# A change to a kernel

A Trainium2 kernel in raw Bass. Each change is traced through the code before it is run; then its result is given, and at the end why.

## The inputs

From the reference program:

~~~python
D_MODEL = 1024
BATCH = 1
SEQ = 512
DEPTH = 2
HEAD_DIM = 64
PLE_DIM = 256
GRID_W = 64
ROPE_THETA = 10000.0
RMS_EPS = 1e-6
D_FF = 2816
A_HEADS = 12
A_KV_HEADS = 4
A_GROUP = A_HEADS // A_KV_HEADS
A_RADIUS = 128
B_PAIRS = ((128, 1), (512, 4), (2048, 16))
B_SLOTS = 4
B_HEADS = B_SLOTS * len(B_PAIRS)
C_HEADS = D_MODEL // HEAD_DIM
NA_KH = 8
NA_KW = 16
A_Q = A_HEADS * HEAD_DIM
A_KV = A_KV_HEADS * HEAD_DIM
B_W = B_HEADS * HEAD_DIM
AB_IN = A_Q + 2 * A_KV + 3 * B_W
AB_OUT = A_Q + B_SLOTS * HEAD_DIM
C_IN = 3 * C_HEADS * HEAD_DIM
C_OUT = C_HEADS * HEAD_DIM
N_EVEN = (DEPTH + 1) // 2
N_ODD = DEPTH // 2
NEG_INF = -1e30
DEPTH_2 = 1
EPS = 1e-6
D_MIX = D_MODEL
HG_HEADS = 4
HG_DK = 128
HG_DV = 128
HG_WIDTH = HG_HEADS * HG_DV
HG_CHUNK = 64
NSA_HEADS = 8
NSA_KV_GROUPS = 2
NSA_HD = 64
NSA_WIDTH = NSA_HEADS * NSA_HD
NSA_KV = NSA_KV_GROUPS * NSA_HD
CMP_BLOCK = 32
CMP_STRIDE = 16
CMP_HIDDEN = 256
SEL_BLOCK = 64
N_SEL = 16
WINDOW = 512
Q_BLOCK = 128
TOP_K = 8
def setup_inputs(seed=0):
    out = dict(first_inputs(seed))
    for name, value in second_inputs(seed + 1).items():
        if name != "x":
            out[name + "_2"] = value
    return out
def setup_inputs(seed=0):
    import zlib
    import numpy as np
    out = dict(_drawn_inputs(seed))
    spreads = {}
    factors = {'sink_a': 56.32,
     'norm1_g_2': 2.969,
     'hg_norm_g_2': 16.467,
     'cmp_pos_k_2': 8.0,
     'cmp_b1_k_2': 60.97,
     'cmp_pos_v_2': 14.085,
     'cmp_b1_v_2': 64.0,
     'final_g_2': 7.93,
     'norm2_g_2': 4.7,
     'router_bias_2': 3.366}
    for name, (base, spread) in spreads.items():
        noise = np.random.default_rng([zlib.crc32(name.encode()), seed]).standard_normal(out[name].shape)
        drawn = base * np.exp(spread * noise) if base else spread * noise
        out[name] = __import__('jax').numpy.asarray(drawn.astype(out[name].dtype))
    for name, factor in factors.items():
        out[name] = (out[name] * factor).astype(out[name].dtype)
    return out
~~~

## The kernel

This version passes the check below. Parts that the changes do not touch are left out, as marked.

~~~python
from contextlib import ExitStack, contextmanager
import numpy as np
import concourse.bass as bass
from concourse import mybir
ALU = mybir.AluOpType
ACT = mybir.ActivationFunctionType
AX = mybir.AxisListType
F32 = mybir.dt.float32
F32R = mybir.dt.float32r
I32 = mybir.dt.int32
P = 128
T = 512
TT = T // P
D = 1024
KD = D // P
# ... lines 16 to 22 left out
N_EXP = 64
EXP_H = 256
TOP_K = 8
MAX_BLOCKS = T * TOP_K // P + N_EXP
# ... lines 27 to 34 left out
NORMS = ["ffn1_0", "mix_0", "ffn2_0", "ple_0", "ffn1_1", "mix_1", "ffn2_1", "ple_1", "first", "norm1", "norm2", "final"]
# ... lines 36 to 44 left out
for _l in range(2):
    PHASES += [(f"gu_{_l}_0", 2 * NF), (f"down_{_l}_0", KD * len(DOWN))]
    PHASES += [("in_ab", 20), ("v_ab", 8), ("out_ab", 8)] if _l == 0 else [("in_c", 16), ("v_c", 8), ("out_c", 8)]
    PHASES += [(f"gu_{_l}_1", 2 * NF), (f"down_{_l}_1", KD * len(DOWN)), (f"pg_{_l}", 8), (f"pp_{_l}", 2)]
PHASES += [("in_2", 20), ("tok_2", 8), ("cmp", 8), ("out_2", 8), ("shared", 6)]
WHOLE = ("cmp", "shared")
BASE, CUT = {}, {}
_at = _cut = 0
for _name, _n in PHASES:
    assert _n % 2 == 0
# ... lines 55 to 61 stand in the diff
for _l in range(2):
    for _k in range(2):
        STAGE_PHASES[f"ffn{_k + 1}_{_l}"] = [f"gu_{_l}_{_k}", f"down_{_l}_{_k}"]
    STAGE_PHASES[f"ple_{_l}"] = [f"pg_{_l}", f"pp_{_l}"]
class Chain:
    def __init__(self, eng, sem):
        self.eng, self.sem, self.n, self.turn = eng, sem, 0, None
    def __call__(self, ins):
        ins.then_inc(self.sem, 1)
        self.n += 1
        self.eng.wait_ge(self.sem, self.n if self.turn is None else self.turn + self.n)
# ... lines 73 to 84 left out
def block_kernel(nc, dr, out, stop_at=None):
    with ExitStack() as ctx:
# ... lines 87 to 99 left out
        with ExitStack() as overlay:
            hid_buf = overlay.enter_context(nc.sbuf_tensor("hid", [P, 2 * NF * T], F32R))
# ... lines 102 to 108 left out
        mask = sb("mask", 3072)
# ... lines 110 to 121 left out
        mod = sb("mod", 64)
        ps_t = ctx.enter_context(nc.psum_tensor("ps", [P, 8 * T], F32))
        h, xn, mixed = tiles(h_buf[:, :], T), tiles(xn_buf[:, :], T), tiles(mixed_buf[:, :], T)
        x_hi, x_lo = tiles(x_hi_buf[:, :], T), tiles(x_lo_buf[:, :], T)
        stage, w_hi, w_lo = ([b[:, s * UNIT:(s + 1) * UNIT] for s in range(2)] for b in (stage_buf, w_hi_buf, w_lo_buf))
        hid_hi, hid_lo = tiles(hid_buf[:, 0:NF * T], T), tiles(hid_buf[:, NF * T:2 * NF * T], T)
        p_buf, p_hi, p_lo = big[:, 8 * T:10 * T], hid_buf[:, 10 * T:12 * T], hid_buf[:, 12 * T:14 * T]
        sq, sil, tmp = tiles(sq_buf[:, :], T), tiles(sil_buf[:, :], T), tiles(tmp_buf[:, :], T)
# ... lines 130 to 138 stand in the diff
            a, n = COLS[name]
            return cols[:, a:a + n]
        consts_in = sem("consts_in")
# ... lines 142 to 153 left out
        xn_ready = sem("xn_ready")
        x_hi_ready = sem("x_hi_ready")
# ... lines 156 to 165 left out
        NORM_N = {n: k for k, n in enumerate(NORMS)}
# ... lines 167 to 175 left out
        def plan_a():
            q, kk = tiles(big[:, 0:12 * T], T), tiles(big[:, 12 * T:20 * T], T)
            v = tiles(big[:, 20 * T:20 * T + 4 * D], D)
            units = []
# ... lines 180 to 193 left out
        def plan_b():
            q, kk = tiles(big[:, 0:12 * T], T), tiles(big[:, 12 * T:20 * T], T)
            v = tiles(big[:, 20 * T:20 * T + 4 * D], D)
            units = []
# ... lines 198 to 214 left out
        def plan_c():
            q, kk = tiles(big[:, 0:8 * T], T), tiles(big[:, 8 * T:16 * T], T)
            v = tiles(big[:, 16 * T:16 * T + 4 * D], D)
            units = []
# ... lines 219 to 239 left out
        def plan_n():
# ... lines 241 to 243 left out
            units = []
# ... lines 245 to 260 left out
        for name, units, sc_banks, pt_banks in (("a", plan_a(), (0, 1, 2), (3, 4)), ("b", plan_b(), (0,), (3,)),
                                                ("c", plan_c(), (0, 1, 2), (3, 4)), ("n", plan_n(), (0,), (3,))):
            ATT[name] = dict(
                units=units, sc=sc_banks, pt=pt_banks,
# ... lines 265 to 290 left out
        tab = {n: sem(f"tab_{n}") for n in (
# ... lines 292 to 297 left out
        raw_upper = [sem(f"raw_upper{j}") for j in range(3)]
        raw_parted = [sem(f"raw_parted{j}") for j in range(3)]
# ... lines 300 to 312 left out
        RAW = 2048
        raw = [big[:, 12288:14336], big[:, 14336:16384], xn_buf[:, 0:RAW]]
        raw_hi = [hid_buf[:, 2 * j * RAW:(2 * j + 1) * RAW] for j in range(3)]
        raw_lo = [hid_buf[:, (2 * j + 1) * RAW:(2 * j + 2) * RAW] for j in range(3)]
# ... lines 317 to 327 left out
        before, iota_t = mask[:, 0:P], mask[:, P:P + T]
        iota_e2 = mask[:, 640:704]
        slot_no, tok_no = mask[:, 704:705], mask[:, 705:709]
        tab_sb = mask[:, 1024:1024 + 2 * MAX_BLOCKS + 8].rearrange("p (b c) -> p b c", c=2)
        tab_f = mask[:, 1280:1280 + MAX_BLOCKS + 4]
# ... lines 333 to 367 left out
        def _(sp):
            sp.dma_start(h_buf[:, :], dr["xT"]).then_inc(consts_in, 16)
# ... lines 370 to 372 left out
            def first_two(phase):
                base, cut = BASE[phase][0], CUT[phase]
                for s in range(2):
                    if phase == "out_2":
                        sp.wait_ge(units_done, base + s - 1)
                    elif base:
                        sp.wait_ge(parted, cut + s - 1)
                    load(phase, 0, s)
            def others(phase):
                (base, n), cut = BASE[phase], CUT[phase]
                if n > 2:
                    with sp.Fori(1, n // 2) as i:
                        for s in range(2):
                            if phase in WHOLE:
                                sp.wait_ge(units_done, i * 2 + (base + s - 1))
                            else:
                                sp.wait_ge(parted, i * 2 + (cut + s - 1))
                            load(phase, i, s)
            def stream(phase):
                first_two(phase)
                others(phase)
            def load_ada(m, first):
                if not first:
                    sp.wait_ge(ada["used"], m + 1 - ADA_S)
                sp.dma_start(ada_w[m % ADA_S], dr["ada"][m, :, :]).then_inc(ada_in[m % ADA_S], 16)
# ... lines 398 to 405 left out
            def att_mask(name, ap, n, after=None):
                if after is not None:
                    sp.wait_ge(*after)
                sp.dma_start(mask[:, 0:n], dr[ap]).then_inc(ATT[name]["mask_in"], 16)
            for st in STAGES:
# ... lines 411 to 414 left out
                elif st.startswith("ple"):
                    l = st[-1]
                    sp.wait_ge(h_ready, NORM_H[f"ple_{l}"])
                    sp.dma_start(p_buf, dr["pT"][int(l), :, :]).then_inc(p_in, 16)
                    stream(f"pg_{l}")
                    stream(f"pp_{l}")
                elif st == "mix_0":
                    att_mask("a", "mask_ab", 2560)
                    stream("in_ab")
                    stream("v_ab")
                    first_two("out_ab")
                    sp.wait_ge(units_done, u("v_ab") + 8)
                    for m in ADA_UNITS[st]:
                        load_ada(m, m < ADA_S)
                    others("out_ab")
                elif st == "mix_1":
                    att_mask("c", "mask_c", 64, (h_ready, H_AT["mix_0"]))
                    stream("in_c")
                    stream("v_c")
                    first_two("out_c")
                    sp.wait_ge(units_done, u("v_c") + 8)
                    for hd in range(16):
                        if hd >= 2:
                            sp.wait_ge(ATT["c"]["sc_read"], TT * (hd - 1))
                        b = 64 + 1024 * (hd % 2)
# ... lines 440 to 447 stand in the diff
                    stream("tok_2")
                    sp.wait_ge(h_ready, H_AT["mix_1"])
                    sp.dma_start(mask[:, 0:1024], dr["mask_h"]).then_inc(hg["mask_in"], 16)
                    stream("cmp")
                    att_mask("n", "mask_n", 641, (hg["o_out"], 4))
                    stream("out_2")
                elif st == "moe":
                    stream("shared")
                    sp.wait_ge(h_ready, H_AT["mix_2"])
                    sp.dma_start(mask[:, 0:709], dr["mask_m"]).then_inc(tab["const_in"], 16)
                    sp.wait_ge(tab["tok_sb"], TT)
                    sp.dma_start(dr["tok"].rearrange("(t p) n -> p t n", p=P), tok).then_inc(tab["tok_out"], 16)
# ... lines 460 to 468 stand in the diff
                    turns = sp.value_load(n_turns[0:1, 0:1], min_val=1, max_val=MAX_BLOCKS // 2)
                    def load_raw(e, j):
                        src = dr["exp_dn" if j == 2 else "exp_gu"][bass.ds(e, 1), :, :].rearrange("a p n -> p (a n)")
                        sp.dma_start(raw[j], src if j == 2 else src[:, j * RAW:(j + 1) * RAW]).then_inc(raw_in[j], 16)
                    def expert_of(b):
                        return sp.value_load(dr["block_e"][0:1, b], min_val=0, max_val=N_EXP - 1)
                    sp.wait_ge(tab["tok_out"], 16)
                    sp.wait_ge(units_done, u("shared") + 4)
# ... lines 477 to 482 stand in the diff
                    with sp.Fori(0, turns) as i:
                        for s in range(2):
                            e1, e2 = expert_of(bass.ds(i * 2 + (s + 1), 1)), expert_of(bass.ds(i * 2 + (s + 2), 1))
                            for j in range(2):
                                sp.wait_ge(raw_parted[j], i * 2 + (s + 2) if j == 0 else i * 4 + (2 * s + 4))
                                load_raw(e2, j)
                            sp.wait_ge(raw_parted[2], i * 2 + (s + 1))
                            load_raw(e1, 2)
            if stop_at is None:
                sp.wait_ge(xn_ready, KD * len(NORMS))
# ... lines 493 to 498 left out
        def _(pe):
# ... lines 500 to 524 left out
            def dense(phase, operand):
                for s in range(2):
                    unit_waits(phase, 0, s)
                    wh, wl = tiles(w_hi[s], P), tiles(w_lo[s], P)
                    for k in range(KD):
                        if s == 0:
                            pe.wait_ge(x_hi_ready, PART_AT[operand] + k + 1)
                        nc.tensor.matmul(ps[:, s, :], wh[:, k, :], x_hi[:, k, :], start=(k == 0), stop=False)
                        nc.tensor.matmul(ps[:, s, :], wl[:, k, :], x_hi[:, k, :], start=False, stop=False)
                for s in range(2):
                    for k in range(KD):
                        if s == 0:
                            pe.wait_ge(x_ready, PART_AT[operand] + k + 1)
# ... lines 538 to 548 left out
            def token_major(phase):
                U, units = BASE[phase]
# ... lines 551 to 567 left out
            def ffn(st):
# ... lines 569 to 572 left out
                U = u(phase)
# ... lines 574 to 586 left out
            def attention(name):
                a = ATT[name]
                units, ns, np_ = a["units"], len(a["sc"]), len(a["pt"])
# ... lines 590 to 665 left out
            def compress():
                U = u("cmp")
# ... lines 668 to 690 left out
                                o, a, b = ps[0:N_CMP, 5, g * HD:g * HD + HD], hb[:, j, g * 31:g * 31 + 31], w2[:, j, :]
                            last = nc.tensor.matmul(o, a, b, start=(j == 0), stop=(j == 1))
                    last.then_inc(cm["kv"], 1)
# ... lines 694 to 699 stand in the diff
            def token_major_tokens():
                for t in range(TT):
                    if t >= 2:
                        pe.wait_ge(tab["tok_sb"], t - 1)
                    for k in range(KD):
                        last = nc.tensor.transpose(ps[:, 2 * (t % 2) + k // 4, (k % 4) * P:(k % 4) * P + P],
                                                   xn[:, k, t * P:t * P + P], eye[:, :])
                    last.then_inc(tab["tok_ps"], 1)
            def ranks():
                pe.wait_ge(tab["sel"], 1)
                pe.wait_ge(tab["const_in"], 16)
# ... lines 711 to 718 left out
                last.then_inc(tab["rank"], 1)
            def turn_tokens(s, n):
                pe.wait_ge(gathered[s], n[0])
                if n[1] is not None:
# ... lines 723 to 726 left out
            def gate_up(s, n):
                pe.wait_ge(bk["xt"], n + 1)
                for j in range(2):
                    pe.wait_ge(raw_parted[j], n + 1 if j == 0 else 2 * n + 2)
# ... lines 731 to 747 left out
            def routed():
                pe.wait_ge(tab["ready"], 1)
                turns_n = pe.value_load(n_turns[0:1, 0:1], min_val=1, max_val=MAX_BLOCKS // 2)
# ... lines 751 to 755 left out
                with pe.Fori(0, turns_n) as i:
                    for s in range(2):
# ... lines 758 to 764 left out
                        pe.wait_ge(raw_parted[2], i * 2 + (s + 1))
                        pe.wait_ge(bk["ol"], i * 2 + (s + 1))
                        wh, wl = tiles(raw_hi[2], D), tiles(raw_lo[2], D)
                        for n in range(2):
                            for j in range(2):
                                c = slice(n * T, (n + 1) * T)
                                last = three(ps[:, 4 + n, :], hid_t_hi[s][:, j, :], hid_t_lo[s][:, j, :],
                                             wh[:, j, c], wl[:, j, c], j == 0, j == 1)
                        last.then_inc(bk["dn"], 1)
# ... lines 774 to 781 stand in the diff
                    for k in range(KD):
                        last = nc.tensor.matmul(ps[:, j, :], w[:, k, :], xn[:, k, :], start=(k == 0), stop=(k == KD - 1))
                    last.then_inc(units_done, 1)
            def expert_dn(w, m, n, hbuf):
                if n is not None:
# ... lines 787 to 791 left out
            for st in STAGES:
                if st.startswith("ffn"):
                    ffn(st)
                elif st.startswith("ple"):
# ... lines 796 to 799 left out
                    U = u(f"pp_{l}")
# ... lines 801 to 810 left out
                elif st == "mix_0":
# ... lines 812 to 818 left out
                    dense("out_ab", "out_ab")
                elif st == "mix_1":
# ... lines 821 to 824 left out
                    for g in range(ADA_G, ADA // 4):
                        ada_group(g)
                    dense("out_c", "out_c")
                elif st == "mix_2":
                    norm_sum("first")
                    norm_sum("norm1")
                    dense("in_2", "norm1")
                    token_major("tok_2")
                    compress()
                    hgrn()
                    attention("n")
# ... lines 836 to 849 stand in the diff
                        pe.wait_ge(loaded[j], 16 * ((U + 4 + j) // 2 + 1))
                        for m in range(4):
# ... lines 852 to 857 left out
        def _(act):
            link = Chain(act, act_own)
            act.dma_start(cols[:, :], dr["cols"]).then_inc(consts_in, 16)
            act.dma_start(rot[:, :], dr["rot"]).then_inc(consts_in, 16)
            act.dma_start(eye[:, :], dr["eye"]).then_inc(consts_in, 16)
            act.wait_ge(consts_in, 64)
            act.wait_ge(set_up, 1)
            def upper(phase, turn, step, j, n=UNIT):
                U = BASE[phase][0] + j
# ... lines 867 to 873 left out
            def squares(name, ready, n):
                for k in range(KD):
                    if ready is not None:
                        act.wait_ge(ready, n + k + 1)
# ... lines 878 to 880 left out
            def norm(name, part=True, shift=None):
                if name in TILEWISE:
                    act.wait_ge(sq_used, TILE_N[name] + KD)
                else:
                    act.wait_ge(sum_ready, SUM_N[name] + 1)
                nc.scalar.activation(std[:, :], ps[:, SUM_BANK[name], :], ACT.Sqrt, bias=eps[:, 0:1], scale=1.0 / D
                                     ).then_inc(std_ready, 1)
                if part:
                    for k in range(KD):
                        operand(k, xn_ready, KD * NORM_N[name] + k + 1, shift=shift)
            def operand(k, *ready, shift=None):
                act.wait_ge(*ready)
# ... lines 893 to 896 left out
                ins.then_inc(x_hi_ready, 1)
            def ffn(st):
                norm(st)
                l, k = st[-1], int(st[3]) - 1
                U = u(f"gu_{l}_{k}")
# ... lines 902 to 911 left out
            def attention(name):
                a = ATT[name]
                units, np_ = a["units"], len(a["pt"])
                for i in range(len(units) + 2):
                    if i < len(units):
# ... lines 917 to 920 left out
                        if un["sink"] is not None:
                            nc.scalar.activation(es[:, b:b + 1], negm[:, 4 * b:4 * b + 1], ACT.Exp,
                                                 bias=col("sink")[:, un["sink"]:un["sink"] + 1])
# ... lines 924 to 983 left out
            for st in STAGES:
# ... lines 985 to 999 left out
                elif st == "mix_0":
                    nc.scalar.activation(mod[:, 56:64], col("c"), ACT.Silu).then_inc(ada["c"], 1)
# ... lines 1002 to 1010 left out
                elif st == "mix_1":
# ... lines 1012 to 1015 left out
                    act.wait_ge(ada["used"], ADA)
                    for k in range(KD):
                        operand(k, ATT["c"]["out"], k + 1)
                    weights("out_c")
                elif st == "mix_2":
                    squares("first", h_ready, H_AT["ple_1"] - KD)
                    norm("first", part=False)
                    squares("norm1", xn_ready, KD * NORM_N["first"])
                    norm("norm1", shift=mod[:, 0:8])
# ... lines 1025 to 1036 left out
                        operand(k, *((hg["o_out"], k + 1) if k < 4 else (ATT["n"]["out"], k - 3)))
                    for j in range(2):
                        upper("out_2", 0, 2, j)
# ... lines 1040 to 1045 stand in the diff
                        act.wait_ge(tab["tok_ps"], t + 1)
                        nc.scalar.activation(tok[:, t, :], ps_t[:, 2 * (t % 2) * T:2 * (t % 2) * T + D], ACT.Copy
                                             ).then_inc(tab["tok_sb"], 1)
                    U = u("shared")
                    act.wait_ge(units_done, U + 4)
# ... lines 1051 to 1057 stand in the diff
                        if used is not None:
                            act.wait_ge(*used)
                        nc.scalar.activation(raw_hi[j], raw[j], ACT.Copy).then_inc(raw_upper[j], 1)
                    def tokens(s, n, used):
                        act.wait_ge(bk["tx"], n)
                        if used is not None:
# ... lines 1064 to 1068 left out
                    for j in range(3):
                        raw_part(j, 0)
                    tokens(0, 1, None)
                    tokens(1, 2, None)
                    raw_part(0, 1, (bk["gua"], 1))
                    silu(0, 2)
                    raw_part(1, 1, (bk["gu"], 2))
                    with act.Fori(0, turns_n) as i:
                        for s in range(2):
# ... lines 1078 to 1080 left out
                            raw_part(0, n + 2, (bk["gua"], n + 2))
# ... lines 1082 to 1092 left out
        def _(pool):
# ... lines 1094 to 1104 left out
            def ada_unit(m):
                pool.wait_ge(ada_in[m % ADA_S], 16 * (m // ADA_S + 1))
                o = ada_acc[m // 4 % len(ada_acc)]
                for j in range(2):
                    k = 2 * (m % 4) + j
                    w = ada_w[m % ADA_S][:, j * T:(j + 1) * T]
                    link(nc.gpsimd.tensor_scalar(o if k == 0 else w, w, mod[:, 56 + k:57 + k], None, ALU.mult))
                    if k > 0:
                        link(nc.gpsimd.tensor_tensor(o, o, w, ALU.add))
                pool.sem_inc(ada["used"], 1)
            def bias_mask(hd):
# ... lines 1116 to 1119 left out
                b = mask[:, a:a + 1024].rearrange("p (a n) -> p a n", n=64)
                last = nc.gpsimd.tensor_tensor(b, b, mask[:, None, 0:64].to_broadcast([P, 16, 64]), ALU.add)
# ... lines 1122 to 1133 left out
            for st in STAGES:
                if st == "mix_1":
                    weights("in_c")
                    weights("v_c")
# ... lines 1138 to 1145 stand in the diff
                elif st == "mix_2":
                    weights("in_2")
                    weights("tok_2")
                    hgrn()
                    for j in range(2):
                        lower("out_2", 0, 2, j)
                    weights("out_2")
                elif st != "moe":
                    for phase in STAGE_PHASES[st]:
                        if phase == "out_ab":
                            pool.wait_ge(ada["c"], 1)
                            for m in ADA_UNITS[st]:
                                ada_unit(m)
                        weights(phase)
                else:
                    pool.wait_ge(tab["pairs"], 1)
                    pool.wait_ge(tab["clear"], 16)
                    for n in range(TT * TOP_K):
                        nc.gpsimd.indirect_dma_start(
                            out=dr["table"], out_offset=bass.IndirectOffsetOnAxis(ap=place[:, n:n + 1], axis=0),
                            in_=pay[:, 2 * n:2 * n + 2], in_offset=None).then_inc(tab["filled"], 16)
                    pool.wait_ge(tab["ready"], 1)
                    turns_n = pool.value_load(n_turns[0:1, 0:1], min_val=1, max_val=MAX_BLOCKS // 2)
                    pool.wait_ge(tab["tok_out"], 16)
                    def gather(s, b, n):
                        nc.gpsimd.tensor_copy(idx[:, s:s + 1], tab_sb[:, b, 0].bitcast(I32)).then_inc(bk["staged"], 1)
# ... lines 1172 to 1176 left out
                    def raw_part(j, n):
                        c = slice(RAW // 2 if j == 1 else 0, RAW)
                        pool.wait_ge(raw_upper[j], n + 1)
                        nc.gpsimd.tensor_tensor(raw_lo[j][:, c], raw[j][:, c], raw_hi[j][:, c].bitcast(F32), ALU.subtract
                                                ).then_inc(raw_parted[j], 1)
                    pool.wait_ge(units_done, u("shared") + 4)
                    for s in range(2):
                        gather(s, slice(s, s + 1), s + 1)
                    raw_part(1, 0)
                    raw_part(2, 0)
                    pool.wait_ge(bk["tx"], 1)
                    gather(0, slice(2, 3), 3)
                    raw_part(1, 1)
                    with pool.Fori(0, turns_n) as i:
                        for s in range(2):
                            pool.wait_ge(bk["tx"], i * 2 + (s + 2))
                            gather(1 - s, bass.ds(i * 2 + (s + 3), 1), i * 2 + (s + 4))
                            raw_part(1, i * 2 + (s + 2))
                            raw_part(2, i * 2 + (s + 1))
                    pool.wait_ge(gathered[0], turns_n * 16 + 32)
        @block.vector
        def _(dve):
# ... lines 1199 to 1201 left out
            dve.sem_inc(evac_done, 2)
            def clear_squares():
                link(nc.vector.memset(acc[:, :], 0.0))
# ... lines 1205 to 1223 stand in the diff
                    hi = x_hi[:, k, :].bitcast(F32)
                    if shift is None:
                        ins = nc.vector.tensor_tensor(x_lo[:, k, :], mixed[:, k, :], hi, ALU.subtract)
                    else:
                        ins = nc.vector.scalar_tensor_tensor(out=x_lo[:, k, :], in0=mixed[:, k, :], scalar=shift[:, k:k + 1],
                                                             in1=hi, op0=ALU.add, op1=ALU.subtract)
                    ins.then_inc(x_ready, 1)
            def residual(phase, name, factor, per=1, bank=0):
                U, n = BASE[phase]
                clear_squares()
                with link.loop(KD // 2, 4) as i:
                    for s in range(2):
# ... lines 1236 to 1239 left out
                        nc.vector.scalar_tensor_tensor(out=hm, in0=ps[:, bank + s, :], scalar=f, in1=hm,
                                                       op0=ALU.mult, op1=ALU.add).then_inc(h_ready, 1)
# ... lines 1242 to 1245 left out
            def modulation(g0, g1):
                dve.wait_ge(ada["ps"], g1)
                c = slice(4 * g0, 4 * g1)
                nc.vector.tensor_tensor(mod[:, c], ps[:, 5, c], col("b_ada")[:, c], ALU.add).then_inc(ada["read"], 1)
            def ffn(st):
# ... lines 1251 to 1254 left out
                with link.loop(NF, 0) as i:
# ... lines 1256 to 1259 left out
                    nc.vector.tensor_tensor(hid_buf[:, bass.ds(i * T + NF * T, T)], tmp[:, 0, :],
                                            hid_buf[:, bass.ds(i * T, T)].bitcast(F32), ALU.subtract).then_inc(hid_ready, 1)
# ... lines 1262 to 1271 left out
            def rope_units(phase, first, n, dst, scale):
                U = u(phase) + first
# ... lines 1274 to 1278 left out
            def copy_units(phase, first, n, dst, scale=1.0):
                U = u(phase) + first
# ... lines 1281 to 1284 left out
            def token_units(phase, first, n, dst, pitch, width=256):
                U = u(phase)
# ... lines 1287 to 1293 left out
            def attention(name):
                a = ATT[name]
                units, ns = a["units"], len(a["sc"])
# ... lines 1297 to 1367 left out
            def compress():
                U = u("cmp")
# ... lines 1370 to 1391 left out
            def hgrn_gates():
# ... lines 1393 to 1398 left out
                nc.vector.tensor_tensor(lbs[:, 4:8], lg[:, 4:8], m, ALU.subtract).then_inc(hg["lbe"], 1)
# ... lines 1400 to 1420 left out
            def hgrn():
                q, f = tiles(big[:, R_HQ:R_HF], T), tiles(big[:, R_HF:R_HG], T)
                dve.wait_ge(hg["mask_in"], 16)
                def diff(i):
# ... lines 1425 to 1429 left out
                    nc.vector.tensor_tensor(hg_e[i % 4].rearrange("p (n c) -> p n c", c=2 * half), bv,
                                            bv[:, :, half - 1:half].to_broadcast([P, T // (2 * half), 2 * half]),
                                            ALU.subtract).then_inc(hg["diff"], 1)
# ... lines 1433 to 1486 left out
            def router():
# ... lines 1488 to 1532 left out
                nc.vector.tensor_scalar(s_buf[:, 2560:2816], s_buf[:, 768:1024], IMM, None, ALU.is_equal).then_inc(tab["sel"], 1)
            def tables():
# ... lines 1535 to 1538 left out
                nc.vector.memset(empty, 0.0).then_inc(tab["zero"], 1)
                dve.wait_ge(tab["const_in"], 16)
                dve.wait_ge(tab["rank"], 1)
# ... lines 1542 to 1555 left out
                link(nc.vector.scalar_tensor_tensor(out=pos, in0=pos, scalar=float(MAX_BLOCKS + 4), in1=blk,
                                                    op0=ALU.mult, op1=ALU.add))
                p3 = tiles(pos, N_EXP)
                link(nc.vector.tensor_tensor(p3, p3, begin[:, None, :].to_broadcast([P, TT, N_EXP]), ALU.add))
                for t in range(TT):
                    ins = nc.vector.tensor_tensor_scan(nth[:, t, :], ones[:, 0:N_EXP], sel[:, t, :], 0.0, ALU.mult, ALU.add)
                link(ins)
                link(nc.vector.tensor_tensor(nth, nth, sel, ALU.mult))
                for t in range(TT):
                    for k in range(TOP_K):
                        n = t * TOP_K + k
                        for c, (src, dst) in enumerate(((p3, posk[:, n:n + 1]), (wr, pay3[:, n, 1:2]))):
                            ins = nc.vector.scalar_tensor_tensor(out=terms[:, 2 * k + c, :], in0=nth[:, t, :], scalar=float(k + 1), in1=src[:, t, :],
                                                                 op0=ALU.is_equal, op1=ALU.mult, accum_out=dst)
                    link(ins)
                    link(nc.vector.tensor_copy(pay3[:, t * TOP_K:(t + 1) * TOP_K, 0].bitcast(I32),
                                               tok_no[:, t:t + 1].to_broadcast([P, TOP_K])))
                nc.vector.tensor_copy(place, posk).then_inc(tab["pairs"], 1)
# ... lines 1574 to 1576 left out
                link(nc.vector.scalar_tensor_tensor(out=blk[:, 0:N_EXP], in0=iota_e2, scalar=end[:, N_EXP - 1:N_EXP],
                                                    in1=ones[:, 0:N_EXP], op0=ALU.is_lt, op1=ALU.mult, accum_out=nt))
                link(nc.vector.tensor_scalar(be, be, float(N_EXP - 1), None, ALU.min))
# ... lines 1580 to 1605 stand in the diff
                                            ).then_inc(bk["xt"], 1)
                def add_sent(i):
                    for m in range(KD):
# ... lines 1609 to 1616 stand in the diff
                hidden(0, slice(0, 1), 1)
                raw_part(1, 1)
                with dve.Fori(0, turns_n) as i:
                    for s in range(2):
                        n = i * 2 + s
                        dve.wait_ge(bk["hth"], n + 1)
                        nc.vector.tensor_tensor(hid_t_lo[s], tiles(ps[:, 3, 0:EXP_H], P), hid_t_hi[s].bitcast(F32),
                                                ALU.subtract).then_inc(bk["hts"], 1)
                        raw_part(0, n + 2)
                        hidden(1 - s, bass.ds(i * 2 + (s + 1), 1), i * 2 + (s + 2))
                        tokens(s, n + 3)
                        raw_part(1, n + 2)
                        if s == 0:
                            add_sent(i)
                        nc.vector.tensor_scalar(send[:, s * T:(s + 1) * T], iota_t, tab_f[:, bass.ds(i * 2 + s, 1)], None,
                                                ALU.is_equal)
                        dve.wait_ge(bk["oh"], i * 2 + (s + 1))
                        nc.vector.tensor_tensor(o_lo[:, s * D:(s + 1) * D], ps_t[:, 4 * T:4 * T + D],
                                                o_hi[:, s * D:(s + 1) * D].bitcast(F32), ALU.subtract).then_inc(bk["ol"], 1)
                add_sent(turns_n)
                dve.wait_ge(bk["added"], turns_n * KD + (KD + 2))
            def expert_add(m, n, first):
# ... lines 1639 to 1642 left out
                else:
                    nc.vector.tensor_tensor(y, y, ps[:, 4 + m % 4, :], ALU.add).then_inc(moe["acc"], 1)
            for st in STAGES:
                if st.startswith("ffn"):
                    ffn(st)
                elif st.startswith("ple"):
# ... lines 1649 to 1652 left out
                    nc.vector.tensor_tensor(p_lo, p_buf, p_hi.bitcast(F32), ALU.subtract).then_inc(p_parted, 1)
                    g = tiles(big[:, 0:8 * T], T)
                    U = u(f"pp_{l}")
                    dve.wait_ge(evac_done, U + 2)
                    for s in range(2):
                        dve.wait_ge(units_done, U + s + 1)
                        for m in range(4):
                            k = 4 * s + m
                            link(nc.vector.tensor_tensor(g[:, k, :], g[:, k, :], ps[:, k, :], ALU.mult))
                            nc.vector.tensor_tensor(h[:, k, :], h[:, k, :], g[:, k, :], ALU.add).then_inc(h_ready, 1)
# ... lines 1663 to 1689 left out
                elif st == "mix_2":
# ... lines 1691 to 1696 left out
                    dve.wait_ge(xn_ready, KD * (NORM_N["first"] + 1))
                    dve.sem_inc(h_ready, KD)
                    norm("norm1", mixed)
                    operand("norm1", shift=mod[:, 0:8])
                    copy_units("in_2", 0, 4, R_HQ, HG_SCALE)
                    copy_units("in_2", 4, 8, R_HF)
                    U = u("in_2") + 12
# ... lines 1704 to 1720 left out
                    link(nc.vector.tensor_scalar(g3[:, :, 0], g3[:, :, 0], mask[:, 640:641], None, ALU.mult))
                    dve.sem_inc(ATT["n"]["qkv"], 1)
                    attention("n")
# ... lines 1724 to 1730 stand in the diff
                    hb = tiles(s_buf[:, 1536:2560], T)
                    for j in range(2):
# ... lines 1733 to 1737 left out
                    for m in range(KD):
                        nc.vector.scalar_tensor_tensor(out=h[:, m, :], in0=mixed[:, m, :], scalar=mod[:, 40 + m:41 + m],
                                                       in1=h[:, m, :], op0=ALU.mult, op1=ALU.add).then_inc(h_ready, 1)
                    norm("final", mixed)
# ... lines 1742 to 1844 left out
def _program(nc, arrays, stop_at=None):
    dr = {n: nc.dram_tensor(f"in_{n}", a.shape, F32, kind="ExternalInput").ap() for n, a in arrays.items()}
    dr["tok"] = nc.dram_tensor("tokens", [T, D], F32, kind="Internal").ap()
    dr["table"] = nc.dram_tensor("slots", [P * (MAX_BLOCKS + 4), 2], F32, kind="Internal").ap()
    dr["block_e"] = nc.dram_tensor("block_experts", [1, P], I32, kind="Internal").ap()
# ... lines 1850 to 1860 left out
~~~

## The check

Each version is built for the chip and then run in the instruction-level simulator with its race detector on. The run must end, and the outputs must be finite and agree with the reference within bounds. A version can fail by a data race, a semaphore race, a deadlock, NaN or inf, wrong values, a read of memory that it has not written, or a refusal by the build. The simulator fills memory that was never written with NaN and refuses most reads of bytes that still belong to an earlier tile.

## Change 1, to the kernel above

~~~diff
--- before.py
+++ after.py
@@ -55,7 +55,8 @@
     BASE[_name], CUT[_name] = (_at, _n), _cut
     _at += _n
     _cut += 0 if _name in WHOLE else _n
-PARTS = ["ffn1_0", "mix_0", "out_ab", "ffn2_0", "ple_0", "ffn1_1", "mix_1", "out_c", "ffn2_1", "ple_1", "norm1", "out_2"]
+PARTS = ["ffn1_0", "mix_0", "out_ab", "ffn2_0", "ple_0", "ffn1_1", "mix_1", "out_c", "ffn2_1", "ple_1", "norm1", "out_2",
+         "norm2"]
 PART_AT = {n: KD * k for k, n in enumerate(PARTS)}
 STAGE_PHASES = {"mix_0": ["in_ab", "v_ab", "out_ab"], "mix_1": ["in_c", "v_c", "out_c"],
                 "mix_2": ["in_2", "tok_2", "cmp", "out_2"], "moe": ["shared"]}
@@ -130,9 +131,8 @@
         ps = tiles(ps_t[:, :], T)
         ada_w = [xn_buf[:, s * UNIT:(s + 1) * UNIT] for s in range(4)]
         ADA, ADA_S = 48, len(ada_w)
-        ADA_UNITS = {"mix_0": range(0, 28), "mix_1": range(28, ADA)}
+        ADA_UNITS = {"mix_0": range(0, 32), "mix_1": range(32, ADA)}
         ADA_G = len(ADA_UNITS["mix_0"]) // 4
-        ADA_HEADS = [[28 + 2 * hd, 29 + 2 * hd] if hd < 4 else [32 + hd] for hd in range(16)]
         ada_acc = [b[:, j, :] for b in (sq, sil, tmp) for j in range(2)] + [std[:, :], rstd[:, :]]
         cos, sin = rot[:, 0:T], rot[:, T:2 * T]
         def col(name):
@@ -440,8 +440,7 @@
                         for r in range(2):
                             sp.dma_start(mask[64 * r:64 * r + 64, b + 64 * r:b + 64 * r + 960],
                                          dr["rpb"][hd, :, :]).then_inc(c_bias_in[hd % 2], 16)
-                        for m in ADA_HEADS[hd]:
-                            load_ada(m, False)
+                        load_ada(ADA_UNITS[st][hd], False)
                     others("out_c")
                 elif st == "mix_2":
                     stream("in_2")
@@ -460,9 +459,6 @@
                     sp.wait_ge(tab["zero"], 1)
                     sp.dma_start(dr["table"].rearrange("(p b) c -> p (b c)", p=P), empty
                                  ).then_inc(tab["clear"], 16)
-                    sp.wait_ge(tab["filled"], 16 * TT * TOP_K)
-                    sp.dma_start(mask[:, 1024:1024 + 2 * MAX_BLOCKS + 8], dr["table"].rearrange("(p b) c -> p (b c)", p=P)
-                                 ).then_inc(tab["in"], 16)
                     sp.wait_ge(tab["blocks"], 1)
                     sp.dma_start(dr["block_e"].rearrange("a p -> p a"), block_e).then_inc(tab["blocks_out"], 16)
                     sp.wait_ge(tab["blocks_out"], 16)
@@ -477,6 +473,9 @@
                     first, second = expert_of(slice(0, 1)), expert_of(slice(1, 2))
                     for j in range(3):
                         load_raw(first, j)
+                    sp.wait_ge(tab["filled"], 16 * TT * TOP_K)
+                    sp.dma_start(mask[:, 1024:1024 + 2 * MAX_BLOCKS + 8], dr["table"].rearrange("(p b) c -> p (b c)", p=P)
+                                 ).then_inc(tab["in"], 16)
                     for j in range(2):
                         sp.wait_ge(raw_parted[j], j + 1)
                         load_raw(second, j)
@@ -694,6 +693,8 @@
             def router():
                 for t in range(TT):
                     for k in range(KD):
+                        if t == 0:
+                            pe.wait_ge(x_hi_ready, PART_AT["norm2"] + k + 1)
                         last = nc.tensor.matmul(ps[:, 4, t * N_EXP:(t + 1) * N_EXP], xn[:, k, t * P:t * P + P],
                                                 tiles(col("router_w"), N_EXP)[:, k, :], start=(k == 0), stop=(k == KD - 1))
                 last.then_inc(rt["lg"], 1)
@@ -774,8 +775,8 @@
                         if s == 0:
                             send_two(i)
                 send_two(turns_n)
-            def expert_gu(U):
-                for j in range(4):
+            def expert_gu(U, units):
+                for j in units:
                     s = j % 2
                     pe.wait_ge(loaded[s], 16 * ((U + j) // 2 + 1))
                     w = tiles(stage[s], P)
@@ -836,14 +837,14 @@
                     dense("out_2", "out_2")
                 elif st == "moe":
                     norm_sum("norm2")
-                    pe.wait_ge(xn_ready, KD * (NORM_N["norm2"] + 1))
                     router()
                     token_major_tokens()
                     U = u("shared")
                     pe.wait_ge(evac_done, U + 2)
                     pe.wait_ge(tab["tok_sb"], TT)
-                    expert_gu(U)
+                    expert_gu(U, range(1))
                     ranks()
+                    expert_gu(U, range(1, 4))
                     hb = tiles(s_buf[:, 1536:2560], T)
                     pe.wait_ge(moe["hid"], 1)
                     for j in range(2):
@@ -1040,6 +1041,10 @@
                     weights("out_2")
                 elif st == "moe":
                     norm("norm2", part=False)
+                    for k in range(KD):
+                        act.wait_ge(xn_ready, KD * NORM_N["norm2"] + k + 1)
+                        nc.scalar.activation(xn[:, k, :], xn[:, k, :], ACT.Identity, bias=mod[:, 24 + k:25 + k]
+                                             ).then_inc(x_hi_ready, 1)
                     act.wait_ge(rt["lg"], 1)
                     nc.scalar.activation(s_buf[:, 0:256], ps[:, 4, 0:256], ACT.Sigmoid).then_inc(rt["sig"], 1)
                     for t in range(TT):
@@ -1051,7 +1056,7 @@
                     for j in range(2):
                         last = nc.scalar.activation(sil[:, j, :], ps[:, j, :], ACT.Silu)
                     last.then_inc(moe["sil"], 1)
-                    act.wait_ge(tab["ready"], 1)
+                    act.wait_ge(tab["blocks"], 1)
                     turns_n = act.value_load(n_turns[0:1, 0:1], min_val=1, max_val=MAX_BLOCKS // 2)
                     def raw_part(j, n, used=None):
                         act.wait_ge(raw_in[j], n * 16 + 16)
@@ -1138,8 +1143,7 @@
                     bias_mask(0)
                     bias_mask(1)
                     for hd in range(16):
-                        for m in ADA_HEADS[hd]:
-                            ada_unit(m)
+                        ada_unit(ADA_UNITS[st][hd])
                         if hd + 2 < 16:
                             bias_mask(hd + 2)
                     weights("out_c")
@@ -1205,19 +1209,14 @@
             def add_square(hm):
                 link(nc.vector.tensor_tensor(sq[:, 0, :], hm, hm, ALU.mult))
                 link(nc.vector.tensor_tensor(acc[:, :], acc[:, :], sq[:, 0, :], ALU.add))
-            def norm(name, dst, shift=None):
+            def norm(name, dst):
                 gain = col(f"g_{name}")
                 dve.wait_ge(std_ready, NORM_N[name] + 1)
                 link(nc.vector.reciprocal(rstd[:, :], std[:, :]))
                 for k in range(KD):
                     ins = nc.vector.scalar_tensor_tensor(out=dst[:, k, :], in0=h[:, k, :], scalar=gain[:, k:k + 1],
                                                          in1=rstd[:, :], op0=ALU.mult, op1=ALU.mult)
-                    if shift is None:
-                        ins.then_inc(xn_ready, 1)
-                    else:
-                        link(ins)
-                        nc.vector.tensor_scalar(dst[:, k, :], dst[:, k, :], shift[:, k:k + 1], None, ALU.add
-                                                ).then_inc(xn_ready, 1)
+                    ins.then_inc(xn_ready, 1)
             def operand(name, shift=None):
                 for k in range(KD):
                     dve.wait_ge(x_hi_ready, PART_AT[name] + k + 1)
@@ -1580,26 +1579,27 @@
                 nc.vector.tensor_copy(block_e, be)
                 nc.vector.tensor_copy(n_turns, nt).then_inc(tab["blocks"], 1)
             def routed():
-                dve.wait_ge(tab["in"], 16)
-                link(nc.vector.tensor_copy(tab_f, tab_sb[:, :, 0].bitcast(I32)))
-                dve.wait_ge(tab["filled"], 16 * TT * TOP_K)
+                def raw_part(j, n):
+                    dve.wait_ge(raw_upper[j], n + 1)
+                    c = slice(0, RAW // 2 if j == 1 else RAW)
+                    nc.vector.tensor_tensor(raw_lo[j][:, c], raw[j][:, c], raw_hi[j][:, c].bitcast(F32), ALU.subtract
+                                            ).then_inc(raw_parted[j], 1)
                 dve.wait_ge(moe["acc"], KD)
                 nc.vector.memset(o_hi[:, :].bitcast(F32), 0.0)
                 nc.vector.memset(o_lo[:, :].bitcast(F32), 0.0)
                 link(nc.vector.memset(send[:, :].bitcast(F32), 0.0))
                 dve.sem_inc(bk["ol"], 1)
                 dve.sem_inc(bk["added"], 2)
+                raw_part(0, 0)
+                raw_part(1, 0)
+                dve.wait_ge(tab["in"], 16)
+                link(nc.vector.tensor_copy(tab_f, tab_sb[:, :, 0].bitcast(I32)))
                 dve.sem_inc(tab["ready"], 1)
                 turns_n = dve.value_load(n_turns[0:1, 0:1], min_val=1, max_val=MAX_BLOCKS // 2)
                 def hidden(s, b, n):
                     dve.wait_ge(bk["sil"], n)
                     nc.vector.scalar_tensor_tensor(out=hid_b[s], in0=sil_b[s], scalar=tab_sb[:, b, 1],
                                                    in1=ps[:, 2, EXP_H:2 * EXP_H], op0=ALU.mult, op1=ALU.mult).then_inc(bk["hid"], 1)
-                def raw_part(j, n):
-                    dve.wait_ge(raw_upper[j], n + 1)
-                    c = slice(0, RAW // 2 if j == 1 else RAW)
-                    nc.vector.tensor_tensor(raw_lo[j][:, c], raw[j][:, c], raw_hi[j][:, c].bitcast(F32), ALU.subtract
-                                            ).then_inc(raw_parted[j], 1)
                 def tokens(s, n):
                     dve.wait_ge(bk["xh"], n)
                     nc.vector.tensor_tensor(xgt_lo[s], tiles(ps_t[:, 0:D], P), xgt_hi[s].bitcast(F32), ALU.subtract
@@ -1609,8 +1609,6 @@
                         dve.wait_ge(bk["sum"], i * KD + (m + 1))
                         nc.vector.tensor_tensor(mixed[:, m, :], mixed[:, m, :], ps[:, 6 + m % 2, :], ALU.add
                                                 ).then_inc(bk["added"], 1)
-                raw_part(0, 0)
-                raw_part(1, 0)
                 tokens(0, 1)
                 tokens(1, 2)
                 raw_part(0, 1)
@@ -1724,7 +1722,7 @@
                     operand("out_2")
                     residual("out_2", st, mod[:, 16:24])
                 elif st == "moe":
-                    norm("norm2", xn, shift=mod[:, 24:32])
+                    norm("norm2", xn)
                     router()
                     tables()
                     dve.wait_ge(moe["sil"], 1)
~~~

### Trace

Step 1. Hunks in order.
- PARTS gains "norm2", so `PART_AT["norm2"]` is 8*12 = 96 on `x_hi_ready`.
- ADA_UNITS becomes 0..31 and 32..47. ADA_G goes from 7 to 8, and ADA_HEADS goes. This touches `ada_acc`, `xn_buf` slots, `mod` and PSUM bank 5 columns.
- SP mix_1: one `load_ada` per head.
- SP moe: the table load into `mask[:, 1024:...]` moves behind the first three `load_raw` calls.
- PE `router` waits on `x_hi_ready` per k at t = 0.
- PE `expert_gu(U, units)` takes a range of units.
- PE moe: the `xn_ready` wait goes; unit 0 of "shared", then `ranks()`, then units 1 to 3.
- ACT moe: in-place Identity with a `mod[:, 24+k]` bias on `xn`, incrementing `x_hi_ready`.
- ACT moe: the wait on `tab["ready"]` becomes one on `tab["blocks"]`.
- Pool mix_1: one `ada_unit` per head.
- DVE `norm` loses `shift`.
- DVE `routed`: `raw_part(0, 0)` and `raw_part(1, 0)` move before the `tab["in"]` wait; the `filled` wait is dropped.
- DVE moe: `norm("norm2", xn)`.

Step 2. Do the `x_hi_ready` counts agree? Twelve earlier parts of eight give 96. ACT adds eight, and PE waits for 97 through 104. Tile k = 0 needs 97, k = 7 needs 104. In `router` at t = 0 all eight are waited for, so t = 1 to 3, the transposes and `expert_gu` read settled `xn`. `x_ready` gets no matching increments, and no printed line waits on it for "norm2". The counts agree.

Step 3. Is the in-place shift ordered? DVE writes `dst[:, k, :]` and increments `xn_ready`; ACT waits `KD * NORM_N["norm2"] + k + 1` before reading tile k. The scale is the default and Identity adds the per-partition bias, which equals the removed `tensor_scalar` add. Columns 24 to 31 of `mod` come from groups 6 and 7, made in mix_0. The operands are SBUF tiles and a [P, 1] bias, which ScalarE takes according to the Trainium skill's ScalarE page.

Step 4. Do the ADA groups still fit? Groups 0 to 7 of mix_0 use `ada_acc` entries 0 to 7, the last being `rstd`. Groups 8 to 11 of mix_1 use entries 0 to 3, so no group shares an entry within a phase. Whether attention a or b uses `rstd` lies in left-out lines. The mix_1 range has 16 units for 16 heads. At hd = 0, `load_ada(32)` waits for used >= 29, and mix_0 left 32. At hd = 4 it waits for 33, which is Pool's unit 32, done before `bias_mask(2)`. At hd = 15 it waits for 44, which is unit 43 at hd = 11; that needs biases only up to head 12, already issued. This part advances.

Step 5. PE's new moe order is followed with numbers. Let B be the base of "shared". PE does `norm_sum`, `router`, `token_major_tokens`, waits `evac_done` and `tok_sb`, then runs `expert_gu(U, range(1))`. That is j = 0, s = 0: one `last.then_inc(units_done, 1)`, so `units_done` is B+1. Next comes `ranks()`, which begins `pe.wait_ge(tab["sel"], 1)` and `pe.wait_ge(tab["const_in"], 16)`.

Step 6. Who raises `tab["const_in"]`? SP does, in the moe branch: `sp.dma_start(mask[:, 0:709], dr["mask_m"]).then_inc(tab["const_in"], 16)`. It stands after `stream("shared")` and a wait on `h_ready`. So the question is whether `stream("shared")` can end while PE stands in `ranks()`.

Step 7. `stream` is `first_two` and then `others`. The phase has n = 6 and is in WHOLE, so `others` runs `sp.Fori(1, 3)` with `sp.wait_ge(units_done, i * 2 + (base + s - 1))`.
- i = 1, s = 0: needs B+1. Unit 0 gives it; unit 2 is loaded.
- i = 1, s = 1: needs B+2, so unit 1 must be done.
- i = 2, s = 0: needs B+3.
- i = 2, s = 1: needs B+4.
Only after the last does SP reach the `mask_m` DMA.

Step 8. Who can raise `units_done` to B+2? Only PE's unit j = 1, which now stands in `expert_gu(U, range(1, 4))`, behind `ranks()`. PE waits for `const_in`; SP, which would issue it, waits for B+2; PE would produce B+2 only past `ranks()`. The cycle does not depend on timing: PE's waits and SP's waits each stop their own stream. In the earlier order units 0 to 3 came first, which took `units_done` to B+4 and released SP. No printed line elsewhere increments `const_in`, and the SP hunks leave `stream("shared")` and the `mask_m` load in place.

Step 9. Could DVE or ACT break the cycle? DVE `tables()` waits for `const_in` and `rank`. ACT waits for `units_done` at U + 4. Pool waits for `tab["pairs"]` from `tables()`. All of them stand behind the same two engines.

Step 10. The remaining places, briefly. `load_raw` now precedes the wait on `filled`, while Pool's indirect DMAs may still read `pay` and `place`; where those lie is in left-out lines. `tok` is guarded by `tok_out`, and `xn` by `units_done` at U + 4. ACT's move to `tab["blocks"]` is needed, since `ready` now follows `raw_part(0, 0)`, which waits for ACT's `raw_upper`; `n_turns` is written by the instruction that raises `blocks`. DVE's dropped `filled` wait is implied by `tab["in"]`, whose DMA SP issues after its own `filled` wait. None of these is reached before the stop in step 8.

Step 11. Weighing: the shift, the counts and the ADA split hold on the printed lines, with `rstd` and the table buffers unseen. The cycle between PE at `ranks()` and SP inside `stream("shared")` is met on every schedule. The forecast is that the run stops in the moe stage with PE waiting for `const_in` and SP waiting for `units_done` at B+2.

Verdict before the run: it deadlocks (chance of passing: 3 in 100).

### Result

The version deadlocked.

~~~text
DeadlockException: Deadlock detected!
simulate(): machine quiescent with 42 timeline(s) still parked — deadlock:
  core 0 I-10494: parked on SemWait { wait: SyncWait { sync_type: semaphore, id: 106, ant_name: Some("units_done"), wait_mode: sem_ge_imm, wait_value: Some(408), wait_reg: None }, receive_overhead_ns: 8 }
  core 0 I-11603: parked on SemWait { wait: SyncWait { sync_type: semaphore, id: 221, ant_name: Some("tab_pairs"), wait_mode: sem_ge_imm, wait_value: Some(1), wait_reg: None }, receive_overhead_ns: 8 }
  core 0 I-15557: parked on SemWait { wait: SyncWait { sync_type: semaphore, id: 213, ant_name: Some("tab_const_in"), wait_mode: sem_ge_imm, wait_value: Some(16), wait_reg: None }, receive_overhead_ns: 11 }
  core 0 I-15981: parked on SemWait { wait: SyncWait { sync_type: semaphore, id: 106, ant_name: Some("units_done"), wait_mode: sem_ge_reg, wait_value: None, wait_reg: Some("SP_tmp_967") }, receive_overhead_ns: 0 }
  core 0 I-7859: parked on SemWait { wait: SyncWait { sync_type: semaphore, id: 213, ant_name: Some("tab_const_in"), wait_mode: sem_ge_imm, wait_value: Some(16), wait_reg: None }, receive_overhead_ns: 29 }
[cut]
~~~

## Trying a fix

Step 8 found this cycle: the `tab_const_in` waits at 16 fit PE in `ranks()` and DVE in `tables()`, and the register wait on `units_done` fits SP inside `stream("shared")`. The mask load must precede `others("shared")`, keeping the new PE order.

~~~diff
--- before.py
+++ after.py
@@ -452,7 +452,8 @@
                     stream("out_2")
                 elif st == "moe":
-                    stream("shared")
+                    first_two("shared")
                     sp.wait_ge(h_ready, H_AT["mix_2"])
                     sp.dma_start(mask[:, 0:709], dr["mask_m"]).then_inc(tab["const_in"], 16)
+                    others("shared")
                     sp.wait_ge(tab["tok_sb"], TT)
                     sp.dma_start(dr["tok"].rearrange("(t p) n -> p t n", p=P), tok).then_inc(tab["tok_out"], 16)
~~~

SP now issues `mask_m` before waiting for unit 1, so `ranks()` gets `const_in`, PE reaches units 1 to 3, and `others` advances to B+4. The `h_ready` guard on `mask` and all counts stay. The risk is a second fault once hidden: the raw loads and the memsets in `routed` no longer wait for `filled`, and the places of `pay` and `place` are not printed. The change probably allows for that. Chance of passing: 76 in 100.

The patched version passed the check.

The pass confirms that moving the load breaks the cycle; nothing was run on a chip. The patch cures the fault and keeps the whole change. Nothing is given up: unit 0 already comes after `H_AT["mix_2"]`. "must precede `others("shared")`" is too strict: preceding the wait for B+2 is enough. "The change probably allows for that" guesses at left-out lines. The printed lines show no other place to mend.

## Why change 1 failed

The rule: each queue issues in order, so a wait stops everything behind it, on PE as on SP. Before the change, `expert_gu(U)` ran all four units ahead of `ranks()`, so the loader was released without the mask load. These are real semaphore waits, so a chip would hang as well (not run).

The trace in hindsight. The cause was reached; steps 6 to 8 decided it and hold. Of the five printed timelines, two fit PE and SP, which form the cycle, and three fit DVE, ACT and Pool, which step 9 puts behind it.

Step 10's "implied by `tab["in"]`" covers only what follows that wait on DVE. The memsets, `raw_part(0, 0)` and `raw_part(1, 0)` now stand before it, so they no longer wait for `filled`, as the try says of the memsets.

Step 4's doubt about `rstd` and step 10's about `pay` and `place` under the early `load_raw` rested on left-out lines. The patched version keeps both changes and passed, so the check does not object to them; for the chip that settles nothing (not run). No second fault showed.

To carry over. When a wait is moved ahead of other work on its queue, follow the queue that makes the increment which meets the wait, and check whether an earlier wait on that queue needs, directly or through other queues, the work now postponed.
